# A change to a kernel

A Trainium2 kernel in raw Bass. Each change is traced through the code before it is run; then its result is given, and at the end why.

## The inputs

From the reference program:

~~~python
D_MODEL = 1024
BATCH = 1
SEQ = 2048
DEPTH = 2
DEC_BATCH = 8
DEC_SEQ = 4
PAST_LEN = 2048
PAGE_SIZE = 128
N_AB = (DEPTH + 1) // 2
N_C = DEPTH // 2
EPS = 1e-6
NEG_INF = -1e30
CHUNK = 64
A_HEADS = 8
A_KV_HEADS = 2
A_HEAD_DIM = 64
A_ROPE_DIM = A_HEAD_DIM // 4
ROPE_THETA = 500000.0
IDX_HEADS = 4
IDX_DIM = 64
IDX_ROPE_DIM = IDX_DIM // 4
TOPK_MAX = 256
Q_BLOCK = 128
A_WIDTH = A_HEADS * A_HEAD_DIM
A_KV_WIDTH = A_KV_HEADS * A_HEAD_DIM
IDX_Q_WIDTH = IDX_HEADS * IDX_DIM
B_HEADS = 4
B_QK_DIM = 64
B_V_DIM = 128
B_QK_WIDTH = B_HEADS * B_QK_DIM
B_WIDTH = B_HEADS * B_V_DIM
RET_THETA = 10000.0
C_QK_HEADS = 4
C_V_HEADS = 8
C_QK_DIM = 128
C_V_DIM = 128
C_QK_WIDTH = C_QK_HEADS * C_QK_DIM
C_WIDTH = C_V_HEADS * C_V_DIM
CONV_W = 4
C_CONV_DIM = 2 * C_QK_WIDTH + C_WIDTH
AB_SIZES = (A_WIDTH, A_KV_WIDTH, A_KV_WIDTH, IDX_Q_WIDTH, IDX_DIM, IDX_HEADS, A_WIDTH,
            B_QK_WIDTH, B_QK_WIDTH, B_WIDTH, B_WIDTH)
AB_IN = sum(AB_SIZES)
C_IN = sum(C_SIZES)
def setup_inputs(seed: int = 0) -> dict:
    key = jax.random.key(seed)
    ks = iter(jax.random.split(key, 24))
    def nrm(shape, scale):
        return scale * jax.random.normal(next(ks), shape, F32)
    n_pages = PAST_LEN // PAGE_SIZE
    n_pool = (DEC_BATCH * n_pages * 5) // 4
    page_table = jax.random.permutation(next(ks), n_pool)[:DEC_BATCH * n_pages]
    page_table = page_table.reshape(DEC_BATCH, n_pages).astype(jnp.int32)
    a_log = jnp.log(jax.random.uniform(next(ks), (N_C, C_V_HEADS), F32, 1.0, 16.0))
    dt = jnp.exp(jax.random.uniform(next(ks), (N_C, C_V_HEADS), F32, math.log(1e-3), math.log(1e-1)))
    dt_bias = dt + jnp.log(-jnp.expm1(-dt))
    return {
        'x_prompt': nrm((BATCH, SEQ, D_MODEL), 1.0),
        'x_sample': nrm((DEC_BATCH, DEC_SEQ, D_MODEL), 1.0),
        'cache_k': nrm((N_AB, n_pool, PAGE_SIZE, A_KV_HEADS, A_HEAD_DIM), 1.0),
        'cache_v': nrm((N_AB, n_pool, PAGE_SIZE, A_KV_HEADS, A_HEAD_DIM), 1.0),
        'cache_kidx': nrm((N_AB, n_pool, PAGE_SIZE, IDX_DIM), 1.0),
        'state_ret': nrm((N_AB, DEC_BATCH, B_HEADS, B_QK_DIM, B_V_DIM), 0.3),
        'state_gdn': nrm((N_C, DEC_BATCH, C_V_HEADS, C_QK_DIM, C_V_DIM), 0.1),
        'state_conv': nrm((N_C, DEC_BATCH, CONV_W - 1, C_CONV_DIM), 1.0),
        'page_table': page_table,
        'norm_w': 1.0 + nrm((DEPTH, D_MODEL), 0.02),
        'w_in_ab': nrm((N_AB, D_MODEL, AB_IN), D_MODEL ** -0.5),
        'w_out_ab': nrm((N_AB, AB_OUT, D_MODEL), AB_OUT ** -0.5),
        'gn_ret': 1.0 + nrm((N_AB, B_WIDTH), 0.02),
        'w_in_c': nrm((N_C, D_MODEL, C_IN), D_MODEL ** -0.5),
        'conv_w': nrm((N_C, CONV_W, C_CONV_DIM), CONV_W ** -0.5),
        'a_log': a_log,
        'dt_bias': dt_bias,
        'gdn_norm': 1.0 + nrm((N_C, C_V_DIM), 0.02),
        'w_out_c': nrm((N_C, C_WIDTH, D_MODEL), C_WIDTH ** -0.5),
        'final_norm': 1.0 + nrm((D_MODEL,), 0.02),
    }
def setup_inputs(seed=0):
    import zlib
    import numpy as np
    out = dict(_drawn_inputs(seed))
    spreads = {}
    factors = {'gn_ret': 5.357,
     'gdn_norm': 21.254,
     'final_norm': 8.0,
     'cache_k': 3.282,
     'cache_kidx': 2.733}
    for name, (base, spread) in spreads.items():
        noise = np.random.default_rng([zlib.crc32(name.encode()), seed]).standard_normal(out[name].shape)
        drawn = base * np.exp(spread * noise) if base else spread * noise
        out[name] = __import__('jax').numpy.asarray(drawn.astype(out[name].dtype))
    for name, factor in factors.items():
        out[name] = (out[name] * factor).astype(out[name].dtype)
    return out
~~~

## The kernel

This version passes the check below. Parts that the changes do not touch are left out, as marked.

~~~python
import concourse.bass as bass
from concourse import mybir
from contextlib import ExitStack
import numpy as np
FP = mybir.dt.float32
BF = mybir.dt.bfloat16
I32 = mybir.dt.int32
ALU = mybir.AluOpType
ACT = mybir.ActivationFunctionType
AX = mybir.AxisListType.X
ds = bass.ds
P = 128
D = 1024
KD = D // P
SEQ, DB, DT = 2048, 8, 4
NT = SEQ // P
# ... lines 17 to 36 left out
GROUPS = 4
GT = NT // GROUPS
CH = 512
# ... lines 40 to 42 left out
CC, CIN = 2048, 3088
# ... lines 44 to 84 left out
def after(n):
    return n + START
def link_in(eng, sem):
    n = [0]
    def link(ins=None):
# ... lines 90 to 102 left out
        return pe.matmul(out, src, ident, start=True, stop=True)
# ... lines 104 to 111 left out
        hT = sb("hT", [P, 3, KD, P])
        junk = sb("squares", [P, D])
        pr = sb("pr_out", [P, 2, AW])
        ident = sb("ident0", [P, P])
        nw0 = sb("nw0", [P, KD])
        ssum, rstd, nhalf = sb("ssum0", [P, 2]), sb("rstd0", [P, 2]), sb("nhalf0", [P, 1])
        ptab = sb("ptab0", [1, DB * NPG], I32)
        npool = io["cache_k"].shape[0]
        PT = [ctx.enter_context(nc.psum_tensor("P0T%d" % k, [P, 512], FP)) for k in range(2)]
        PA = [ctx.enter_context(nc.psum_tensor("P0A%d" % k, [P, 512], FP)) for k in range(6)]
# ... lines 122 to 267 left out
                    key_pages(pool, *eighths[t])
# ... lines 269 to 274 stand in the diff
    steps = []
    def add(place, engine, name, *which):
        steps.append((place, engine, name, which))
    for n in range(-4, NT):
# ... lines 279 to 339 left out
        if t >= 0:
# ... lines 341 to 359 left out
# ... lines 360 to 365 stand in the diff
# ... lines 366 to 369 left out
def sample_steps(add):
# ... lines 371 to 389 left out
# ... lines 390 to 395 stand in the diff
    else:
        add(place, "act", "signs", s, k)
        add(place + 1.6, "act", "side", s, k)
        add(place + 3.2, "act", "move", s, k)
def layer0_mixers(nc, io, S):
    ctx = ExitStack()
    with ctx:
        def sb(name, shape, dt=FP):
            return ctx.enter_context(nc.sbuf_tensor(name, shape, dt))
        pra, prb = sb("pra", [P, AW]), sb("prb", [P, ABW - AW])
        hT, wb = sb("hT_ahead", [P, KD, P]), sb("wb", [P, 4, 2, CH])
        kT, ikT = sb("kT", [P, SEQ]), sb("ikT", [P, SEQ])
        vst = sb("vst", [P, NT, P])
        isc = sb("isc", [P, 3, SKEYS])
# ... lines 410 to 413 left out
        ident, cmask = sb("ident", [P, P]), sb("cmask_t", [P, P])
# ... lines 415 to 434 left out
# ... lines 435 to 440 stand in the diff
# ... lines 441 to 451 left out
        def ps(name):
            return ctx.enter_context(nc.psum_tensor(name, [P, 512], FP))
        PX = [ps("PX0"), ps("PX1")]
        PS = [ps("PS0"), ps("PS1")]
        PB = ps("PB")
        PT = [ps("PT0"), ps("PT1")]
        PO = ps("PO")
# ... lines 459 to 463 left out
        COLS = {t: widths(t) for t in range(NT)}
        LAST = {t: len(COLS[t]) - 1 for t in range(NT)}
        PAIRS = [(t, r) for t in range(NT) for r in range(4)]
        def nth(name, *which):
            return after(NTH[(name,) + which])
# ... lines 469 to 481 left out
        def _(pe):
# ... lines 483 to 642 left out
            def turn_o(t):
                pe.wait_ge(S["o_copied"], nth("copy_o", t))
# ... lines 645 to 650 stand in the diff
# ... lines 651 to 664 left out
                elif name == "project":
                    project(*which)
                elif name == "turn_p":
# ... lines 668 to 673 stand in the diff
# ... lines 674 to 681 left out
        def _(act):
# ... lines 683 to 743 left out
            def exponents(t, r):
                act.wait_ge(S["max_ready"], nth("maxima", t, r))
                for a in range(2):
                    row, col = sm[:, 2 * (r % 2) + a, 0:(t + 1) * P], 2 * r + a
                    act.activation(row, row, ACT.Exp, bias=negm[:, t % 2, col:col + 1], scale=HD ** -0.5,
                                   accum_out=rsum[:, t % 2, col:col + 1]).then_inc(S["exp_done"], 1)
# ... lines 750 to 763 left out
            def s_rectify(c):
                w = s_width(c)
                act.wait_ge(S["s_index_ps"], after(c + 1))
                if c >= 2:
                    act.wait_ge(S["s_weight_ps"], after(c - 1))
                act.activation(relu[:, c % 2, 0:w], PS[0][:, 0:w], ACT.Relu, scale=1.0 / 16).then_inc(S["s_relu_done"], 1)
            def copy_o(t):
                act.wait_ge(S["v_done"], nth("times_v", t, 3, LAST[t]))
# ... lines 772 to 777 stand in the diff
# ... lines 778 to 794 left out
                elif name == "keep_b":
                    keep_b(*which)
                elif name == "exp":
# ... lines 798 to 803 stand in the diff
# ... lines 804 to 807 left out
        def _(dve):
            link, fresh = link_in(dve, S["dve_link"])
            def weigh(f, c, j):
                u, w = unit("weigh", f, c, j), COLS[f][c]
                dst = isc[:, f % 3, c * CH:c * CH + w]
# ... lines 813 to 881 left out
                dve.scalar_tensor_tensor(tie, order, need, tie, ALU.is_le, ALU.mult).then_inc(S["ranked"], 1)
# ... lines 883 to 949 left out
                dve.tensor_copy(s_row[:, c * CH:c * CH + w], PS[1][0:SR, 0:w]).then_inc(S["s_scored"], 1)
# ... lines 951 to 1004 left out
            def gn_square(f):
# ... lines 1006 to 1011 stand in the diff
# ... lines 1012 to 1044 left out
                elif name == "s_count":
# ... lines 1046 to 1051 stand in the diff
        def _(pool):
# ... lines 1053 to 1142 left out
                pool.tensor_scalar(s_wsel, s_rep, s_wcol, None, ALU.mult).then_inc(S["s_selected"], 1)
# ... lines 1144 to 1171 left out
        def _(sp):
# ... lines 1173 to 1238 left out
            def store_yb(f):
                sp.wait_ge(S["gn_gated"], nth("gn_gate", f))
                sp.dma_start(io["yab_all"][f * P:(f + 1) * P, 512:1024], yb[:, :]).then_inc(S["yb_stored"], 16)
# ... lines 1242 to 1247 stand in the diff
                elif name == "load_h":
# ... lines 1249 to 1259 left out
                elif name == "s_load":
# ... lines 1261 to 1266 stand in the diff
                    store_ya(*which)
            sp.wait_ge(S["kv_stored"], after(48 * NT))
            sp.wait_ge(S["sample_stored"], after(16))
            sp.wait_ge(S["s_mask_stored"], after(16 * 4 * HB))
# ... lines 1271 to 1276 stand in the diff
    c0_loaded hT_sb hT_stored0 hT_stored1 hT_stored2 idx_kept m_evac m_ps n0_ready pr_stored0 pr_stored1
    ptab0_loaded rstd0_ready ss0_ready value_kept w0_loaded0 w0_loaded1 w0_loaded2 x0_loaded0 x0_loaded1 x0_loaded2 x0_scaled xT_ps"""
LAYER0_SIGNALS = """
    a_gated a_loaded a_out b_copied b_kept b_turned bounded c_loaded causal_ready counted exp_done
    gates_ready gn_centred gn_gated gn_squared gn_summed h_loaded index_ps inverted iw_kept k_copied k_turned
    kdecayed kv_stored mask_ready masked max_ready moved o_copied o_turned over_counted over_ready p_copied p_turned projected
    q_copied q_turned qdecayed ranked relu_done ret_copied ret_masked ret_out_ps ret_state_ps ret_stored
# ... lines 1284 to 1290 stand in the diff
    tanh4 v4_0 v4_1 vm4 vt4 ya4 yab4 yb4 z4_loaded zeroed4 zeroed5"""
# ... lines 1292 to 1298 stand in the diff
    s_raw_ready s_rawT_ps s_cvh_ready s_cvt_ready s_cv_ready s_crow_ps s_crow_ready s_stored"""
# ... lines 1300 to 1304 left out
AHEAD_SIGNALS = """
# ... lines 1306 to 1317 left out
def layer0_samples(nc, io, S):
    ctx = ExitStack()
    with ctx:
        def sb(name, shape, dt=FP):
            return ctx.enter_context(nc.sbuf_tensor(name, shape, dt))
        def ps(name):
            return ctx.enter_context(nc.psum_tensor(name, [P, 512], FP))
# ... lines 1325 to 1340 left out
        ident = sb("ident4", [P, P])
# ... lines 1342 to 1362 left out
        PA = [ps("SA0"), ps("SA1")]
        PS = [ps("SS0"), ps("SS1")]
        PT = [ps("ST0"), ps("ST1")]
# ... lines 1366 to 1713 left out
def layer0_out_and_conv(nc, io, S, ab_all, ident, arena):
    ctx = ExitStack()
    with ctx:
        def sb(name, shape, dt=FP):
            return ctx.enter_context(nc.sbuf_tensor(name, shape, dt))
        def ps(name):
            return ctx.enter_context(nc.psum_tensor(name, [P, 512], FP))
        w_c = sb("w_c", [P, KD, CC])
        w_o = arena[:, W_O:W_CZ].rearrange("p (c d) -> p c d", c=KD)
        w_z = arena[:, W_CZ:Y_T].rearrange("p (c d) -> p c d", c=KD)
        hT = sb("hT2", [P, KD, GT * P])
        rows4 = sb("rows4", [P, 4, D])
        yab, hn, xin, y1 = [rows4[:, i, :] for i in range(4)]
# ... lines 1727 to 1732 left out
        cw = sb("cw", [P, CONV, NBLK])
        nw1 = sb("nw1", [P, KD])
        gn = sb("gn_t", [P, P])
        zg = sb("zg", [P, 512])
        nhalf = sb("nhalf2", [P, 1])
        stat = sb("stat2", [P, 2])
        ssum, rstd = stat[:, 0:1], stat[:, 1:2]
        rep = sb("rep2", [P, SR])
# ... lines 1741 to 1744 left out
        crw = spare[0:3 + DB * 3, :]
# ... lines 1746 to 1749 left out
        kept_rows = space[0:3 + DB * 3, 0:CC]
# ... lines 1751 to 1756 stand in the diff
        PB = [ps("QB0"), ps("QB1")]
# ... lines 1758 to 1761 left out
        cqk, sq, Cc, T, Xs, xtmp, Y = [m[n] for n in ("cqk", "sq", "Cc", "T", "Xs", "xtmp", "Y")]
# ... lines 1763 to 1779 left out
# ... lines 1780 to 1818 stand in the diff
# ... lines 1819 to 1854 left out
            def sample_in():
                sp.wait_ge(S["pre_ready"], after(1))
                for q in range(4):
                    sp.dma_start(s_yab[fold(q), :], io["yab_all"][NEW, 256 * q:256 * q + 256]).then_inc(S["s_yab_loaded"], 16)
                for q in range(4):
                    sp.dma_start(s_xin[fold(q), :], io["x_all"][NEW, 256 * q:256 * q + 256]).then_inc(S["s_x_loaded"], 16)
            def pad_rows():
                empty = io["x_all"][SEQ + SR:ROWS, :]
                for dst in (io["y1_all"][SEQ + SR:ROWS, :], io["zg_all"][SEQ + SR:ROWS, :],
                            io["c_all"][SEQ + SR:ROWS, 0:D], io["c_all"][SEQ + SR:ROWS, D:CC]):
                    sp.dma_start(dst, empty).then_inc(S["pad_stored"], 16)
# ... lines 1866 to 1869 left out
            def sample_z_out():
                sp.wait_ge(S["s_zg_ready"], after(1))
                for q in range(4):
                    sp.dma_start(io["zg_all"][NEW, 256 * q:256 * q + 256], s_zg[fold(q), :]).then_inc(S["s_zg_stored"], 16)
            def sample_rows_out():
                sp.wait_ge(S["s_crow_ready"], after(1))
# ... lines 1876 to 1887 stand in the diff
                    if s:
                        ahead(T, GT - 1 - s if last else 3)
# ... lines 1890 to 1917 stand in the diff
            sp.wait_ge(S["s_zg_stored"], after(64))
            sp.wait_ge(S["s_stored"], after(64))
            for k in range(2):
                sp.wait_ge(S["c_stored%d" % k], after(16 * NBLK // 2 * NT))
# ... lines 1922 to 1937 stand in the diff
                        ins = pe.matmul(PS[n][:, :], yT[:, c, :], w_o[:, c, n * 512:(n + 1) * 512],
                                        start=(c == 0), stop=(c == KD - 1))
                    ins.then_inc(S["y1_ps"], 1)
            def turn_h(T, s):
                pe.wait_ge(S["hn2_ready"], after(T + 1))
                pe.wait_ge(S["hT2_sb"], after(2 * T))
                for u in range(2):
                    for k in range(4):
                        c = 4 * u + k
                        ins = pe.transpose(PB[u][:, k * P:(k + 1) * P], hn[:, c * P:(c + 1) * P], ident[:, :])
                    ins.then_inc(S["hT2_ps"], 1)
            def z_proj(T, s, G, last=False):
# ... lines 1950 to 1957 stand in the diff
                        pe.wait_ge(S["z_free"], after(3 * T + 1))
# ... lines 1959 to 1965 left out
                    if last and n == 1:
# ... lines 1967 to 1979 stand in the diff
# ... lines 1980 to 2076 left out
            def level6_first():
# ... lines 2078 to 2080 left out
                                    start=True, stop=True)
# ... lines 2082 to 2091 stand in the diff
                                            start=(c == 0), stop=(c == KD - 1))
# ... lines 2093 to 2123 left out
                    if b >= 2:
# ... lines 2125 to 2130 left out
                        for s in range(GT):
                            ins = pe.transpose(PA[b % 2][:, s * P:(s + 1) * P], cva[:, b % 2, s * P:(s + 1) * P],
                                               ident[:, :])
# ... lines 2134 to 2148 stand in the diff
                        sample_out_proj()
# ... lines 2150 to 2167 stand in the diff
            pe.wait_ge(S["p6_sb"], after(1))
# ... lines 2169 to 2175 left out
        def _(act):
# ... lines 2177 to 2310 left out
            def ahead(T, s, left):
# ... lines 2312 to 2323 stand in the diff
                    if last and s == GT - 1:
                        sample_squares()
                    z_gate(T, G, last and s == GT - 1)
                blocks(G, last)
                if not last:
# ... lines 2329 to 2344 stand in the diff
                    for k in range(4):
                        c = 4 * u + k
                        h = hT[:, c, s * P:(s + 1) * P]
# ... lines 2348 to 2360 stand in the diff
                act.wait_ge(S["cs_ps"], after(q + 1))
                act.copy(kept_rows[:, q * 512:(q + 1) * 512], PT[q % 2][0:27, :]).then_inc(S["cs_ready"], 1)
        @block.vector
# ... lines 2364 to 2373 stand in the diff
            def z_gate(T):
                for n in range(2):
# ... lines 2376 to 2379 left out
                    dve.wait_ge(S["z_free"], after(3 * T + n + 1))
                    dve.tensor_tensor(zg[:, :].rearrange("p (h d) -> p h d", d=P),
                                      zg[:, :].rearrange("p (h d) -> p h d", d=P),
# ... lines 2383 to 2389 stand in the diff
# ... lines 2390 to 2405 left out
            def sample_conv():
                def taps(k):
                    return s_cw[:, k, :].unsqueeze(2).unsqueeze(3).to_broadcast([P, NBLK, DB, DT])
                def seen(k):
# ... lines 2410 to 2416 stand in the diff
# ... lines 2417 to 2467 left out
            def normed(t):
                dve.wait_ge(S["qk_rs"], after(t + 1))
                dve.wait_ge(S["kt_ready"], after(t))
                dve.wait_ge(S["qkT_ps"], after(2 * t))
                dve.tensor_tensor(qkn, cqk.rearrange("p (h d) -> p h d", d=P),
                                  rs8.unsqueeze(2).to_broadcast([P, GH, P]), ALU.mult).then_inc(S["qkn_ready"], 1)
# ... lines 2474 to 2530 left out
                    dve.tensor_copy(tails[:, b, :], r[:, N:N + 3]).then_inc(S["tail_kept"], 1)
# ... lines 2532 to 2581 left out
            def rows(G, u, b, N):
                dve.wait_ge(S["crow_ps"], after(u + 1))
                dve.wait_ge(S["c_stored%d" % (b % 2)], after(16 * GT * (G * (NBLK // 2) + b // 2)))
                dve.tensor_copy(crow[:, b % 2, 0:N], PA[b % 2][:, 0:N]).then_inc(S["crow_ready"], 1)
# ... lines 2586 to 2602 stand in the diff
            dve.tensor_scalar(cw[:, :, :], cw[:, :, :], 0.5, None, ALU.mult).then_inc(S["const2_ready"], 1)
            dve.tensor_scalar(gn[:, :], gn[:, :], 0.5, None, ALU.mult).then_inc(S["const2_ready"], 1)
# ... lines 2605 to 2618 stand in the diff
# ... lines 2619 to 2723 left out
        cqk, sq, Cc, T, Xs, xtmp, Y = [m[n] for n in ("cqk", "sq", "Cc", "T", "Xs", "xtmp", "Y")]
# ... lines 2725 to 3205 left out
            def normed(t):
                dve.wait_ge(S["qk_rs"], after(t + 1))
                dve.wait_ge(S["kt_ready"], after(t))
                dve.wait_ge(S["qkT_ps"], after(2 * t))
                dve.tensor_tensor(qkn[:, :, :], cqk[:, :].rearrange("p (h d) -> p h d", d=P), col(rs8),
                                  ALU.mult).then_inc(S["qkn_ready"], 1)
# ... lines 3212 to 3428 left out
        ahead = {n: ctx.enter_context(nc.semaphore(n)) for n in AHEAD_SIGNALS.split()}
# ... lines 3430 to 3457 left out
            with nc.sbuf_tensor("ab_all", [P, NT + 1, 16], FP) as ab_all:
# ... lines 3459 to 3504 left out
    io = {}
    for name, a in arrays.items():
        io[name] = nc.dram_tensor(f"in_{name}", a.shape, mybir.dt.from_np(a.dtype), kind="ExternalInput").ap()
    for name, shape in OUTS.items():
        io[name] = nc.dram_tensor(f"out_{name}", shape, FP, kind="ExternalOutput").ap()
# ... lines 3510 to 3519 left out
~~~

## The check

Each version is built for the chip and then run in the instruction-level simulator with its race detector on. The run must end, and the outputs must be finite and agree with the reference within bounds. A version can fail by a data race, a semaphore race, a deadlock, NaN or inf, wrong values, a read of memory that it has not written, or a refusal by the build. The simulator fills memory that was never written with NaN and refuses most reads of bytes that still belong to an earlier tile.

## Change 1, to the kernel above

~~~diff
--- before.py
+++ after.py
@@ -269,6 +269,7 @@
 B_TURN = (1, 2, 0, 3)
 FILL = 4
 TWO_H = 6
+NPRE = 8
 def widths(t):
     return [min(CH, (t + 1) * P - c) for c in range(0, (t + 1) * P, CH)]
 def mixers_order():
@@ -360,6 +361,7 @@
             add(b + 103, "dve", "out_a", t)
             add(b + 104, "sp", "store_ya", t)
     sample_steps(add)
+    out_steps(add)
     steps.sort(key=lambda s: s[0])
     order, nth, count = {}, {}, {}
     for _, engine, name, which in steps:
@@ -390,6 +392,19 @@
     add(-8, "dve", "s_rank")
     for i in range(HB):
         add(60 + 10 * i, "sp", "s_store", i)
+def out_steps(add):
+    add(1292, "sp", "o_weights")
+    for T in range(NPRE):
+        b = 1304.0 + 36.0 * T
+        add(b - 11, "sp", "o_rows", T)
+        add(b - 3, "sp", "o_x", T)
+        for u in range(2):
+            add(b + 6 * u, "pe", "o_turn", T, u)
+            add(b + 6 * u + 1, "act", "o_copy", T, u)
+            for h in range(2):
+                add(b + 12 + 12 * u + 6 * h, "pe", "o_product", T, u, h)
+            add(b + 19.5 + 12 * u, "dve", "o_add", T, u)
+        add(b + 33, "sp", "o_store", T)
 def search_step(add, place, s, k):
     if s % 2 == 0:
         add(place, "dve", "count", s, k)
@@ -435,6 +450,12 @@
         negm, rsum, rinv = sb("negm", [P, 2, AH]), sb("rsum", [P, 2, AH]), sb("rinv", [P, AH])
         iwc = sb("iwc", [P, 2, 4])
         gsum, gsq, grs, nhalf = [sb("gn%d" % i, [P, RH]) for i in range(4)]
+        o_yab, o_x, o_y1 = pra[:, 0:D], prb[:, 0:D], prb[:, D:2 * D]
+        def o_w(c, n):
+            if c < 4:
+                return wb[:, c, n, :]
+            place = (ikT[:, :], isc[:, 1, :])[c // 2 - 2]
+            return place[:, (c % 2) * D + n * CH:(c % 2) * D + (n + 1) * CH]
         s_row = isc[0:SR, 1, :]
         s_halves, s_mid, s_cnt = halves[0:SR, 1, :], mid[0:SR, 1:2], cnt[0:SR, 1:2]
         s_lo, s_hi, s_rng = [lohi[0:SR, 1, i:i + 1] for i in range(3)]
@@ -645,6 +666,29 @@
                 for r in range(4):
                     ins = pe.transpose(PO[:, r * P:(r + 1) * P], oT[:, r * P:(r + 1) * P], ident[:, :])
                 ins.then_inc(S["o_turned"], 1)
+            def o_turn(T, u):
+                pe.wait_ge(S["o_rows_loaded"], after(16 * (T + 1)))
+                if u:
+                    pe.wait_ge(S["oy_copied"], after(2 * T + 1))
+                elif T:
+                    pe.wait_ge(S["o1_ready"], after(2 * T))
+                else:
+                    pe.wait_ge(S["b_kept"], nth("keep_b", NT, 3))
+                for k in range(4):
+                    c = 4 * u + k
+                    ins = pe.transpose(PB[:, k * P:(k + 1) * P], o_yab[:, c * P:(c + 1) * P], ident[:, :])
+                ins.then_inc(S["oy_turned"], 1)
+            def o_product(T, n, h):
+                if h == 0:
+                    if n == 0:
+                        pe.wait_ge(S["oy_copied"], after(2 * T + 2))
+                        pe.wait_ge(S["wo_loaded"], after(16 * KD))
+                    else:
+                        pe.wait_ge(S["o1_ready"], after(2 * T + 1))
+                for c in range(4 * h, 4 * h + 4):
+                    ins = pe.matmul(PB[:, :], hT[:, c, :], o_w(c, n), start=(c == 0), stop=(c == KD - 1))
+                if h:
+                    ins.then_inc(S["o1_ps"], 1)
             for name, which in ORDER["pe"]:
                 if name == "turn_q":
                     turn_q(*which)
@@ -668,6 +712,10 @@
                     turn_p(*which)
                 elif name == "turn_o":
                     turn_o(*which)
+                elif name == "o_turn":
+                    o_turn(*which)
+                elif name == "o_product":
+                    o_product(*which)
                 elif name == "s_turn":
                     s_turn()
                 elif name == "s_blocks":
@@ -772,6 +820,9 @@
                 if t:
                     act.wait_ge(S["o_turned"], nth("turn_o", t - 1))
                 act.copy(oT[:, :], PO[:, :]).then_inc(S["o_copied"], 1)
+            def o_copy(T, u):
+                act.wait_ge(S["oy_turned"], after(2 * T + u + 1))
+                act.copy(hT[:, 4 * u:4 * u + 4, :].rearrange("p c t -> p (c t)"), PB[:, :]).then_inc(S["oy_copied"], 1)
             act.wait_ge(S["c_loaded"], after(16 * 9))
             for name, which in ORDER["act"]:
                 if name == "copy_q":
@@ -798,6 +849,8 @@
                     exponents(*which)
                 elif name == "copy_o":
                     copy_o(*which)
+                elif name == "o_copy":
+                    o_copy(*which)
                 elif name == "s_copy":
                     s_copy(*which)
                 elif name == "s_relu":
@@ -1006,6 +1059,12 @@
                 dve.wait_ge(S["gn_centred"], nth("gn_centre", f))
                 dve.tensor_reduce(gsq[:, :], gq[:, :].rearrange("p (h d) -> p h d", d=RV), AX, ALU.add)\
                    .then_inc(S["gn_squared"], 1)
+            def o_add(T, n):
+                dve.wait_ge(S["o_x_loaded"], after(16 * (T + 1)))
+                dve.wait_ge(S["o1_stored"], after(16 * T))
+                dve.wait_ge(S["o1_ps"], after(2 * T + n + 1))
+                dve.tensor_tensor(o_y1[:, n * CH:(n + 1) * CH], o_x[:, n * CH:(n + 1) * CH], PB[:, :], ALU.add)\
+                   .then_inc(S["o1_ready"], 1)
             dve.wait_ge(S["c_loaded"], after(16 * 9))
             for name, which in ORDER["dve"]:
                 if name == "weigh":
@@ -1046,6 +1105,8 @@
                     s_count(*which)
                 elif name == "s_rank":
                     s_rank()
+                elif name == "o_add":
+                    o_add(*which)
                 else:
                     gn_square(*which)
         @block.gpsimd
@@ -1242,6 +1303,34 @@
             def store_ya(t):
                 sp.wait_ge(S["a_out"], nth("out_a", t))
                 sp.dma_start(io["yab_all"][t * P:(t + 1) * P, 0:512], ya[:, :]).then_inc(S["ya_stored"], 16)
+            def o_weights():
+                sp.wait_ge(S["projected"], nth("project", NT, 3, 3))
+                for c in range(4):
+                    sp.dma_start(wb[:, c, :, :].rearrange("p a w -> p (a w)"), io["w_out_ab"][c * P:(c + 1) * P, :])\
+                      .then_inc(S["wo_loaded"], 16)
+                sp.wait_ge(S["index_ps"], nth("index", NT - 1, LAST[NT - 1], 1))
+                sp.wait_ge(S["ranked"], nth("rank", NT - 3))
+                for c in range(4, KD):
+                    place = (ikT[:, :], isc[:, 1, :])[c // 2 - 2]
+                    sp.dma_start(place[:, (c % 2) * D:(c % 2 + 1) * D], io["w_out_ab"][c * P:(c + 1) * P, :])\
+                      .then_inc(S["wo_loaded"], 16)
+            def o_rows(T):
+                if T == 0:
+                    sp.wait_ge(S["kv_stored"], after(48 * NT))
+                    sp.wait_ge(S["ya_stored"], after(16 * NPRE))
+                    sp.wait_ge(S["yb_stored"], after(16 * NPRE))
+                else:
+                    sp.wait_ge(S["oy_turned"], after(2 * T))
+                sp.dma_start(o_yab, io["yab_all"][T * P:(T + 1) * P, :]).then_inc(S["o_rows_loaded"], 16)
+            def o_x_in(T):
+                if T == 0:
+                    sp.wait_ge(S["sample_stored"], after(16))
+                else:
+                    sp.wait_ge(S["o1_ready"], after(2 * T))
+                sp.dma_start(o_x, io["x_all"][T * P:(T + 1) * P, :]).then_inc(S["o_x_loaded"], 16)
+            def o_store(T):
+                sp.wait_ge(S["o1_ready"], after(2 * T + 2))
+                sp.dma_start(io["y1_all"][T * P:(T + 1) * P, :], o_y1).then_inc(S["o1_stored"], 16)
             for name, which in ORDER["sp"]:
                 if name == "load":
                     load(*which)
@@ -1261,6 +1350,14 @@
                     s_load()
                 elif name == "s_stage":
                     s_stage(*which)
+                elif name == "o_weights":
+                    o_weights()
+                elif name == "o_rows":
+                    o_rows(*which)
+                elif name == "o_x":
+                    o_x_in(*which)
+                elif name == "o_store":
+                    o_store(*which)
                 elif name == "s_store":
                     s_store(*which)
                 else:
@@ -1271,6 +1368,7 @@
             sp.wait_ge(S["ya_stored"], after(16 * NT))
             sp.wait_ge(S["yb_stored"], after(16 * NT))
             sp.wait_ge(S["ret_stored"], after(64))
+            sp.wait_ge(S["o1_stored"], after(16 * NPRE))
 NBLK = CC // P
 CONV = 4
 PROJECT_SIGNALS = """
@@ -1284,7 +1382,8 @@
     ret_updated roped sample_stored scores_ps side_taken signs_sum tanh_done v_done values_kept w_loaded0
     w_loaded1 w_loaded2 w_loaded3 weighed ya_stored yb_stored zeroed
     s_blocks_ps s_bounded s_c_loaded s_copied0 s_copied1 s_index_ps s_mask_ready s_mask_stored s_relu_done s_roped
-    s_rows_loaded s_scored s_selected s_spread_done s_staged0 s_staged1 s_turned s_weight_ps"""
+    s_rows_loaded s_scored s_selected s_spread_done s_staged0 s_staged1 s_turned s_weight_ps
+    o_rows_loaded o_x_loaded oy_turned oy_copied o1_ps o1_ready o1_stored wo_loaded"""
 SAMPLES_SIGNALS = """
     c4_loaded const4 exp4 gr4 gs4 kd4 kt_ps kt_sb new_out nm4 pt4_ps pt4_sb0 pt4_sb1 pv4 q4_ps qbm4 qkb4 qm4
     ra4_ps ra4_sb ro4_ps rope4 rows4_loaded rs4_upd rs_loaded rs_stored s4_mx s4_ps stage0 stage1 su4_ps tails4
@@ -1292,7 +1391,8 @@
 CONV_SIGNALS = """
     blk_ps c2_loaded c_stored0 c_stored1 const2_ready crow_ps crow_ready cs_ps cs_ready cv_ready cv_stored
     cvh_ready cvt_ready hT2_ps hT2_sb hn2_ready pre_kept pre_loaded pre_ps pre_ready raw_ready rstd2_ready
-    ss2_ready tail_kept w2c_loaded w2o_loaded0 w2o_loaded1 w2z_loaded x2_loaded y1_ps y1_ready y1_stored yT_ps
+    ss2_ready tail_kept w2c_loaded0 w2c_loaded1 w2c_loaded2 w2c_loaded3 w2o_loaded0 w2o_loaded1 w2z_loaded0
+    w2z_loaded1 y1_loaded x2_loaded y1_ps y1_ready y1_stored yT_ps
     yT_sb yab2_loaded z_free z_ps zg_ready zg_stored zt_ready
     pad_stored s_yab_loaded s_x_loaded s_yT_ps s_yT_sb s_y1_ps s_y1_ready s_y1_stored s_ss_ready s_sum_ps
     s_mean_ready s_rstd_ready s_hn_ready s_hT_ps s_hT_sb s_z_ps s_zt_ready s_zg_ready s_zg_stored s_raw_ps
@@ -1751,6 +1851,8 @@
         s_raw, s_cva, s_tmp, s_cvt, s_cvo, s_crow = [space[:, 512 * i:512 * i + 512] for i in range(6)]
         s_x = space[:, 3072:3072 + NBLK * DB * (DT + 3)].rearrange("p (b n t) -> p b n t", n=DB, t=DT + 3)
         tails, pre = kept[:, :, 0:3], kept[:, :, 3:27]
+        def y1_of(T):
+            return xin[:, :] if T < NPRE and T % 2 else y1[:, :]
         PA = [ps("QA0"), ps("QA1")]
         PS = [ps("QS0"), ps("QS1")]
         PT = [ps("QT0"), ps("QT1")]
@@ -1780,39 +1882,47 @@
         Z_CUTS = [(0, 512), (512, 1024), (1024, CIN - CC)]
         @block.sync
         def _(sp):
-            for dst, src in ((ident[:, :], io["ident"]), (nw1[:, :], io["norm1_t"]), (gn[:, :], io["gdn_rows"]),
-                             (cw[:, :, :].rearrange("p k b -> p (k b)"), io["conv_t"]), (rep[:, :], io["rep"])):
-                sp.dma_start(dst, src).then_inc(S["c2_loaded"], 16)
-            sp.dma_start(yab[:, :], io["yab_all"][0:P, :]).then_inc(S["yab2_loaded"], 16)
-            sp.dma_start(crw[0:DB * 3, :], io["state_conv"]).then_inc(S["pre_loaded"], 16)
-            for n in range(2):
-                if n:
-                    sp.dma_start(xin[:, :], io["x_all"][0:P, :]).then_inc(S["x2_loaded"], 16)
+            def y1_in(T):
+                if T >= 2:
+                    sp.wait_ge(S["hn2_ready"], after(T - 1))
+                sp.dma_start(y1_of(T), io["y1_all"][T * P:(T + 1) * P, :]).then_inc(S["y1_loaded"], 16)
+            def w_z_in(n):
+                a, b = (0, 512) if n == 0 else (512, CIN - CC)
                 for c in range(KD):
-                    sp.dma_start(w_o[:, c, n * 512:(n + 1) * 512], io["w_out_ab"][c * P:(c + 1) * P, n * 512:(n + 1) * 512])\
-                      .then_inc(S["w2o_loaded%d" % n], 16)
-            for c in range(KD):
-                sp.dma_start(w_z[:, c, :], io["w_in_c"][c * P:(c + 1) * P, CC:CIN]).then_inc(S["w2z_loaded"], 16)
+                    sp.dma_start(w_z[:, c, a:b], io["w_in_c"][c * P:(c + 1) * P, CC + a:CC + b])\
+                      .then_inc(S["w2z_loaded%d" % n], 16)
+            def w_c_in(n):
+                for c in range(KD):
+                    sp.dma_start(w_c[:, c, n * 512:(n + 1) * 512], io["w_in_c"][c * P:(c + 1) * P, n * 512:(n + 1) * 512])\
+                      .then_inc(S["w2c_loaded%d" % n], 16)
+            def w_o_in():
+                for n in range(2):
+                    for c in range(KD):
+                        sp.dma_start(w_o[:, c, n * 512:(n + 1) * 512],
+                                     io["w_out_ab"][c * P:(c + 1) * P, n * 512:(n + 1) * 512])\
+                          .then_inc(S["w2o_loaded%d" % n], 16)
             def rows_in(T):
-                sp.wait_ge(S["yT_ps"], after(2 * T))
-                sp.dma_start(yab[:, :], io["yab_all"][ds(T * P, P), :]).then_inc(S["yab2_loaded"], 16)
+                sp.wait_ge(S["yT_ps"], after(2 * (T - NPRE)))
+                sp.dma_start(yab[:, :], io["yab_all"][T * P:(T + 1) * P, :]).then_inc(S["yab2_loaded"], 16)
             def x_in(T):
-                sp.wait_ge(S["y1_ready"], after(2 * T))
-                sp.dma_start(xin[:, :], io["x_all"][ds(T * P, P), :]).then_inc(S["x2_loaded"], 16)
+                if T == NPRE:
+                    sp.wait_ge(S["hn2_ready"], after(NPRE))
+                sp.wait_ge(S["y1_ready"], after(2 * (T - NPRE)))
+                sp.dma_start(xin[:, :], io["x_all"][T * P:(T + 1) * P, :]).then_inc(S["x2_loaded"], 16)
             def sub_out(T):
-                sp.wait_ge(S["y1_ready"], after(2 * T + 2))
-                sp.dma_start(io["y1_all"][ds(T * P, P), :], y1[:, :]).then_inc(S["y1_stored"], 16)
+                sp.wait_ge(S["y1_ready"], after(2 * (T - NPRE) + 2))
+                sp.dma_start(io["y1_all"][T * P:(T + 1) * P, :], y1[:, :]).then_inc(S["y1_stored"], 16)
             def z_out(T):
                 for k in range(2):
                     sp.wait_ge(S["zg_ready"], after(2 * T + k + 1))
-                    sp.dma_start(io["zg_all"][ds(T * P, P), k * 512:(k + 1) * 512], zg[:, :])\
+                    sp.dma_start(io["zg_all"][T * P:(T + 1) * P, k * 512:(k + 1) * 512], zg[:, :])\
                       .then_inc(S["zg_stored"], 16)
             def blocks(G, sample):
                 for b in range(NBLK):
                     u = NBLK * G + b
                     sp.wait_ge(S["crow_ready"], after(u + 1))
                     for s in range(GT):
-                        sp.dma_start(io["c_all"][ds((G * GT + s) * P, P), b * P:(b + 1) * P],
+                        sp.dma_start(io["c_all"][(G * GT + s) * P:(G * GT + s + 1) * P, b * P:(b + 1) * P],
                                      crow[:, b % 2, s * P:(s + 1) * P]).then_inc(S["c_stored%d" % (b % 2)], 16)
                     if sample and b == 1:
                         sample_z_out()
@@ -1876,12 +1986,15 @@
                 for q in range(4):
                     sp.dma_start(io["c_all"][NEW, 512 * q:512 * q + 512], s_crow[fold(q), :]).then_inc(S["s_stored"], 16)
             def ahead(T, left):
-                if left >= 1:
+                if left >= 1 and T + 1 >= NPRE:
                     sub_out(T + 1)
-                if left >= 2:
+                if left >= 2 and T + 2 >= NPRE:
                     x_in(T + 2)
                 if left >= 3:
-                    rows_in(T + 3)
+                    if T + 3 >= NPRE:
+                        rows_in(T + 3)
+                    else:
+                        y1_in(T + 3)
             def group(G, last):
                 for s in range(GT):
                     T = G * GT + s
@@ -1890,28 +2003,36 @@
                     if last and s == GT - 1:
                         sample_sub_out()
                     z_out(T)
+                    if T == 1:
+                        sample_in()
+                        pad_rows()
                 if last:
                     delta_in()
                 blocks(G, last)
                 if not last:
                     ahead(G * GT + GT, 3)
-            rows_in(1)
-            sub_out(0)
-            x_in(1)
-            rows_in(2)
-            for c in range(KD):
-                sp.dma_start(w_c[:, c, 0:CC], io["w_in_c"][c * P:(c + 1) * P, 0:CC]).then_inc(S["w2c_loaded"], 16)
-            ahead(0, 3)
-            sample_in()
-            pad_rows()
-            with sp.Fori(0, GROUPS - 1) as G:
-                group(G, False)
-            group(GROUPS - 1, True)
+            sp.dma_start(ident[:, :], io["ident"]).then_inc(S["c2_loaded"], 16)
+            y1_in(0)
+            for dst, src in ((nw1[:, :], io["norm1_t"]), (gn[:, :], io["gdn_rows"]),
+                             (cw[:, :, :].rearrange("p k b -> p (k b)"), io["conv_t"]), (rep[:, :], io["rep"])):
+                sp.dma_start(dst, src).then_inc(S["c2_loaded"], 16)
+            w_z_in(0)
+            y1_in(1)
+            w_z_in(1)
+            sp.dma_start(crw[0:DB * 3, :], io["state_conv"]).then_inc(S["pre_loaded"], 16)
+            y1_in(2)
+            w_c_in(0)
+            y1_in(3)
+            for n in range(1, 4):
+                w_c_in(n)
+            w_o_in()
+            for G in range(GROUPS):
+                group(G, G == GROUPS - 1)
             sp.wait_ge(S["cs_ready"], after(4))
             sp.dma_start(io["conv_prompt"], kept_rows[0:3, :]).then_inc(S["cv_stored"], 16)
             sp.dma_start(io["conv_sample"], kept_rows[3:27, :]).then_inc(S["cv_stored"], 16)
             sp.wait_ge(S["cv_stored"], after(32))
-            sp.wait_ge(S["y1_stored"], after(16 * NT))
+            sp.wait_ge(S["y1_stored"], after(16 * (NT - NPRE)))
             sp.wait_ge(S["zg_stored"], after(32 * NT))
             sp.wait_ge(S["pad_stored"], after(64))
             sp.wait_ge(S["s_y1_stored"], after(64))
@@ -1922,16 +2043,18 @@
         @block.tensor
         def _(pe):
             def turn_y(T):
-                pe.wait_ge(S["yab2_loaded"], after(16 * (T + 1)))
-                pe.wait_ge(S["yT_sb"], after(2 * T))
+                pe.wait_ge(S["yab2_loaded"], after(16 * (T - NPRE + 1)))
+                pe.wait_ge(S["yT_sb"], after(2 * (T - NPRE)))
+                if T == NPRE:
+                    pe.wait_ge(S["pre_ready"], after(1))
                 for u in range(2):
                     for k in range(4):
                         c = 4 * u + k
                         ins = pe.transpose(PT[u][:, k * P:(k + 1) * P], yab[:, c * P:(c + 1) * P], ident[:, :])
                     ins.then_inc(S["yT_ps"], 1)
             def out_proj(T):
-                pe.wait_ge(S["yT_sb"], after(2 * T + 2))
-                pe.wait_ge(S["y1_ready"], after(2 * T))
+                pe.wait_ge(S["yT_sb"], after(2 * (T - NPRE) + 2))
+                pe.wait_ge(S["y1_ready"], after(2 * (T - NPRE)))
                 for n in range(2):
                     pe.wait_ge(S["w2o_loaded%d" % n], after(16 * KD))
                     for c in range(KD):
@@ -1950,8 +2073,8 @@
                 pe.wait_ge(S["hT2_sb"], after(2 * T + 2))
                 if s == 0:
                     pe.wait_ge(S["crow_ready"], after(G * NBLK))
-                pe.wait_ge(S["w2z_loaded"], after(16 * KD))
                 for n, (a, b) in enumerate(Z_CUTS):
+                    pe.wait_ge(S["w2z_loaded%d" % min(n, 1)], after(16 * KD))
                     if n < 2:
                         pe.wait_ge(S["z_free"], after(3 * T))
                     else:
@@ -1967,13 +2090,13 @@
                         sample_turn_h()
             def sample_turn_y():
                 pe.wait_ge(S["s_yab_loaded"], after(64))
-                pe.wait_ge(S["yT_sb"], after(2 * NT))
+                pe.wait_ge(S["yT_sb"], after(2 * (NT - NPRE)))
                 for u in range(2):
                     ins = pe.transpose(PT[0][:, u * P:(u + 1) * P], s_yab[:, u * P:(u + 1) * P], ident[:, :])
                 ins.then_inc(S["s_yT_ps"], 1)
             def sample_out_proj():
                 pe.wait_ge(S["s_yT_sb"], after(1))
-                pe.wait_ge(S["y1_ready"], after(2 * NT))
+                pe.wait_ge(S["y1_ready"], after(2 * (NT - NPRE)))
                 for c in range(KD):
                     for q in range(4):
                         ins = pe.matmul(PS[0][fold(q), 0:256], s_yT[:, c, :], w_o[:, c, 256 * q:256 * q + 256],
@@ -2082,10 +2205,10 @@
                 ins.then_inc(S["p6_ps"], 1)
             def blocks(G, sample):
                 N = GT * P
-                pe.wait_ge(S["w2c_loaded"], after(16 * KD))
                 for b in range(NBLK + 2):
                     u = G * NBLK + b
                     if b < NBLK:
+                        pe.wait_ge(S["w2c_loaded%d" % (b // 4)], after(16 * KD))
                         pe.wait_ge(S["raw_ready"], after(u - 1) if b >= 2 else after(G * NBLK))
                         for c in range(KD):
                             ins = pe.matmul(PB[b % 2][:, 0:N], w_c[:, c, b * P:(b + 1) * P], hT[:, c, 0:N],
@@ -2134,15 +2257,31 @@
                         ins.then_inc(S["crow_ps"], 1)
             def ahead(T, s, left):
                 turn_h(T, s)
-                if left >= 1:
+                if left >= 1 and T + 1 >= NPRE:
                     out_proj(T + 1)
-                if left >= 2:
+                if left >= 2 and T + 2 >= NPRE:
                     turn_y(T + 2)
+            def short_ahead(T, s):
+                if s < GT - 1:
+                    turn_h(T + 1, s + 1)
+                if T + 1 >= NPRE:
+                    out_proj(T + 1)
+                if T + 2 >= NPRE:
+                    turn_y(T + 2)
+            def turn_state():
+                pe.wait_ge(S["pre_loaded"], after(16))
+                for b in range(NBLK):
+                    ins = pe.transpose(PT[1][:, b * 24:(b + 1) * 24], crw[0:24, b * P:(b + 1) * P], ident[0:24, 0:24])
+                ins.then_inc(S["pre_ps"], 1)
             def group(G, last):
                 for s in range(GT):
                     T = G * GT + s
-                    if s:
+                    if T < NPRE:
+                        short_ahead(T, s)
+                    elif s:
                         ahead(T, s, GT - 1 - s if last else 3)
+                    if T == 1:
+                        turn_state()
                     if last and s == GT - 2:
                         sample_turn_y()
                     if last and s == GT - 1:
@@ -2150,18 +2289,9 @@
                     z_proj(T, s, G, last and s == GT - 1)
                 blocks(G, last)
             pe.wait_ge(S["c2_loaded"], after(16 * 5))
-            pe.wait_ge(S["pre_loaded"], after(16))
-            for b in range(NBLK):
-                ins = pe.transpose(PT[1][:, b * 24:(b + 1) * 24], crw[0:24, b * P:(b + 1) * P], ident[0:24, 0:24])
-            ins.then_inc(S["pre_ps"], 1)
-            pe.wait_ge(S["pre_ready"], after(1))
-            turn_y(0)
-            out_proj(0)
-            turn_y(1)
-            ahead(0, 0, 3)
-            with pe.Fori(0, GROUPS - 1) as G:
-                group(G, False)
-            group(GROUPS - 1, True)
+            turn_h(0, 0)
+            for G in range(GROUPS):
+                group(G, G == GROUPS - 1)
             pe.wait_ge(S["tail_kept"], after(NBLK * GROUPS))
             pe.wait_ge(S["pre_kept"], after(1))
             pe.wait_ge(S["s_crow_ready"], after(1))
@@ -2312,12 +2442,23 @@
                 sub_back(T, s)
                 if left >= 1:
                     normed(T + 1)
-                if left >= 2:
+                if left >= 2 and T + 2 >= NPRE:
+                    turned_y(T + 2)
+            def short_ahead(T, s):
+                if s < GT - 1:
+                    sub_back(T + 1, s + 1)
+                    if T + 2 < NPRE:
+                        normed(T + 2)
+                if T + 1 >= NPRE:
+                    normed(T + 1)
+                if T + 2 >= NPRE:
                     turned_y(T + 2)
             def group(G, last):
                 for s in range(GT):
                     T = G * GT + s
-                    if s:
+                    if T < NPRE:
+                        short_ahead(T, s)
+                    elif s:
                         ahead(T, s, GT - 1 - s if last else 3)
                     if last and s == GT - 2:
                         sample_turned_y()
@@ -2329,16 +2470,19 @@
                     ahead(G * GT + GT, 0, 3)
             def turned_y(T):
                 for u in range(2):
-                    act.wait_ge(S["yT_ps"], after(2 * T + u + 1))
+                    act.wait_ge(S["yT_ps"], after(2 * (T - NPRE) + u + 1))
                     act.copy(yT[:, 4 * u:4 * u + 4, :].rearrange("p c t -> p (c t)"), PT[u][:, :])\
                        .then_inc(S["yT_sb"], 1)
             def normed(T):
-                act.wait_ge(S["y1_ready"], after(2 * T + 2))
+                if T < NPRE:
+                    act.wait_ge(S["y1_loaded"], after(16 * (T + 1)))
+                else:
+                    act.wait_ge(S["y1_ready"], after(2 * (T - NPRE) + 2))
                 act.wait_ge(S["hT2_ps"], after(2 * T))
-                act.activation(hn[:, :], y1[:, :], ACT.Square, accum_out=ssum).then_inc(S["ss2_ready"], 1)
+                act.activation(hn[:, :], y1_of(T), ACT.Square, accum_out=ssum).then_inc(S["ss2_ready"], 1)
                 act.wait_ge(S["ss2_ready"], after(T + 1))
                 act.wait_ge(S["rstd2_ready"], after(T + 1))
-                act.activation(hn[:, :], y1[:, :], ACT.Copy, scale=rstd).then_inc(S["hn2_ready"], 1)
+                act.activation(hn[:, :], y1_of(T), ACT.Copy, scale=rstd).then_inc(S["hn2_ready"], 1)
             def sub_back(T, s):
                 for u in range(2):
                     act.wait_ge(S["hT2_ps"], after(2 * T + u + 1))
@@ -2348,13 +2492,11 @@
                         ins = act.activation(h, PB[u][:, k * P:(k + 1) * P], ACT.Copy, scale=nw1[:, c:c + 1])
                     ins.then_inc(S["hT2_sb"], 1)
             act.wait_ge(S["c2_loaded"], after(16 * 5))
-            turned_y(0)
             normed(0)
-            turned_y(1)
-            ahead(0, 0, 3)
-            with act.Fori(0, GROUPS - 1) as G:
-                group(G, False)
-            group(GROUPS - 1, True)
+            sub_back(0, 0)
+            normed(1)
+            for G in range(GROUPS):
+                group(G, G == GROUPS - 1)
             act.wait_ge(S["s_zg_stored"], after(64))
             act.wait_ge(S["s_y1_stored"], after(64))
             for q in range(4):
@@ -2364,10 +2506,10 @@
         def _(dve):
             link, fresh = link_in(dve, S["dve_link"])
             def residual(T):
-                dve.wait_ge(S["x2_loaded"], after(16 * (T + 1)))
+                dve.wait_ge(S["x2_loaded"], after(16 * (T - NPRE + 1)))
                 for n in range(2):
-                    dve.wait_ge(S["y1_ps"], after(2 * T + n + 1))
-                    dve.wait_ge(S["y1_stored"], after(16 * T))
+                    dve.wait_ge(S["y1_ps"], after(2 * (T - NPRE) + n + 1))
+                    dve.wait_ge(S["y1_stored"], after(16 * (T - NPRE)))
                     dve.wait_ge(S["hn2_ready"], after(T))
                     dve.tensor_tensor(y1[:, n * 512:(n + 1) * 512], xin[:, n * 512:(n + 1) * 512], PS[n][:, :],
                                       ALU.add).then_inc(S["y1_ready"], 1)
@@ -2383,7 +2525,7 @@
                                       gn[:, :].unsqueeze(1).to_broadcast([P, 4, P]), ALU.mult)\
                        .then_inc(S["zg_ready"], 1)
                 dve.wait_ge(S["z_ps"], after(3 * T + 3))
-                dve.tensor_copy(ab_all[:, ds(T, 1), :], PA[0][:, 0:16].unsqueeze(1)).then_inc(S["z_free"], 1)
+                dve.tensor_copy(ab_all[:, T, :], PA[0][:, 0:16]).then_inc(S["z_free"], 1)
             def sample_residual():
                 dve.wait_ge(S["s_x_loaded"], after(64))
                 dve.wait_ge(S["s_y1_ps"], after(1))
@@ -2410,7 +2552,7 @@
                     return s_x[:, :, :, k:k + DT]
                 av = s_cva.rearrange("p (b n t) -> p b n t", n=DB, t=DT)
                 tv = s_tmp.rearrange("p (b n t) -> p b n t", n=DB, t=DT)
-                dve.wait_ge(S["y1_stored"], after(16 * NT))
+                dve.wait_ge(S["y1_stored"], after(16 * (NT - NPRE)))
                 dve.tensor_copy(s_cw[:, :, :].rearrange("p k (u q) -> p k u q", u=4),
                                 cw[:, :, :].rearrange("p k (q u) -> p k u q", u=4))
                 for u in range(4):
@@ -2586,17 +2728,23 @@
             def group(G, last):
                 for s in range(GT):
                     T = G * GT + s
-                    if s and not (last and s == GT - 1):
+                    if s and T + 1 >= NPRE and not (last and s == GT - 1):
                         residual(T + 1)
                     if last and s == GT - 1:
                         sample_residual()
                         sample_mean()
                     z_gate(T)
+                    if T == 1:
+                        keep_state()
                 if last:
                     sample_turned_h()
                 blocks(G, last)
-                if not last:
+                if not last and G * GT + GT + 1 >= NPRE:
                     residual(G * GT + GT + 1)
+            def keep_state():
+                dve.wait_ge(S["pre_ps"], after(1))
+                dve.tensor_copy(pre, PT[1][:, 0:NBLK * 24].rearrange("p (b t) -> p b t", t=24)).then_inc(S["pre_ready"], 1)
+                dve.wait_ge(S["pre_ready"], after(1))
             dve.memset(nhalf[:, :], -0.5).then_inc(S["const2_ready"], 1)
             dve.memset(tails, 0.0).then_inc(S["const2_ready"], 1)
             dve.wait_ge(S["c2_loaded"], after(16 * 5))
@@ -2605,14 +2753,8 @@
             dve.memset(ab_all[:, NT, :], 0.0).then_inc(S["const2_ready"], 1)
             dve.memset(s_stat[:, :], 0.0).then_inc(S["const2_ready"], 1)
             dve.wait_ge(S["const2_ready"], after(6))
-            dve.wait_ge(S["pre_ps"], after(1))
-            dve.tensor_copy(pre, PT[1][:, 0:NBLK * 24].rearrange("p (b t) -> p b t", t=24)).then_inc(S["pre_ready"], 1)
-            dve.wait_ge(S["pre_ready"], after(1))
-            residual(0)
-            residual(1)
-            with dve.Fori(0, GROUPS - 1) as G:
-                group(G, False)
-            group(GROUPS - 1, True)
+            for G in range(GROUPS):
+                group(G, G == GROUPS - 1)
         @block.gpsimd
         def _(pool):
             link, fresh = link_in(pool, S["pool_link"])
~~~

### Trace

1. Hunks in order.
- Planner: `NPRE = 8`, `out_steps` adds o_weights, o_rows, o_x, o_turn, o_copy, o_product, o_add, o_store for tiles 0 to 7, at places 1292 onward.
- Mixer buffers: `o_yab` over `pra`, `o_x`/`o_y1` over `prb`, `o_w` over `wb`, `ikT`, `isc[:,1]`; `hT` and bank `PB` are reused.
- Mixer engines: new PE, ACT, DVE and SP functions, eight new semaphores, a final wait on `o1_stored`.
- Conv signals: `w2c_loaded` split in four, `w2z_loaded` in two, `y1_loaded` added.
- Conv buffers: `y1_of(T)` is `xin` for odd T below 8, otherwise `y1`.
- Conv SP, PE, ACT, DVE: tiles 0 to 7 load y1 instead of computing it; counters are rebased by NPRE; Fori becomes a Python loop; state transposes move to T == 1.

2. Do the aliases fit? AB_SIZES up to the index heads give 512+128+128+256+64+4 = 1092, and the rest is 512+256+256+512+512 = 2048. With `pra` at AW and `prb` at ABW - AW, which matches those two groups, `pra[:, 0:1024]` and `prb[:, 1024:2048]` fit. AW itself is on a line left out. `wb[:, c]` is 2 by 512 and takes one 1024-wide weight row; `o_w(c, n)` for c = 4..7 picks ikT for 4 and 5, isc[:,1] for 6 and 7, matching the DMA's `c // 2 - 2`. The shapes agree.

3. Are the old contents finished with? `o_weights` waits `nth("project", NT, 3, 3)`, the last index product of tile 15, and `rank` of tile 13, the last tile with f % 3 == 1. `o_rows(0)` follows on SP and also waits `kv_stored` 48*NT. `o_x_in(0)` waits `sample_stored`. Whether other left-out readers of `pra` or `prb` remain cannot be seen.

4. PB in the mixers, T=0: o_turn u=0 waits `keep_b(NT,3)`; copy 0; u=1 waits `oy_copied` 1; copy 1; product n=0 waits 2; o_add 0 sets `o1_ready` 1; product n=1 waits 1; add 1 sets 2. T=1 u=0 waits `o1_ready` 2. T=7 u=0 waits 14, the adds of tiles 0 to 6. Every change of engine on the bank has a wait. Products h=0 and h=1 form one group, opened at c == 0 and closed at c == 7; nothing of these steps touches PB in between.

5. DMA counters in the mixers. Load T+1 of `o_yab` waits `oy_turned` 2T+2, whose turn waited load T in full. Load T+1 of `o_x` waits `o1_ready` 2T+2, after `o_x_loaded` 16(T+1). Store T+1 waits adds that waited `o1_stored` 16(T+1). `wo_loaded` is only awaited at its total, 128. So each of these semaphores has one DMA in flight, or a wait for the full sum.

6. Conv order, first trips. ACT: normed(0), sub_back(0), normed(1). PE: turn_h(0), then short_ahead(0) turns tile 1. SP: y1_in(0), constants, w_z_in(0), y1_in(1), w_z_in(1), state, y1_in(2) waiting `hn2_ready` 1, w_c_in(0), y1_in(3) waiting 2. normed(1) needs `hT2_ps` 2, from turn_h(0). No cycle appears.

7. The crossover at tile 8. rows_in(8) comes from ahead(5), x_in(8) from ahead(6) with `hn2_ready` 8, which frees xin from tile 7. PE T=6 turns y 8, T=7 runs out_proj(8); ACT T=6 copies it and T=7 norms 8; DVE at T=7 runs residual(8), at group end residual(9). Rebased waits start at 0. PE's `ahead` for the next group lies in lines left out, as does SP's call at s > 0. The printed pieces pair up.

8. State move. turn_state writes PT[1] at T=1, keep_state copies it after z_gate(1), and turn_y(8) waits `pre_ready` before PT is reused. SP's sample_in follows z_out(1) and waits `pre_ready`. This closes in the printed order.

9. Now `y1_loaded`, by the test of step 5. Writer: `sp.dma_start(y1_of(T), ...).then_inc(S["y1_loaded"], 16)`, with a wait only `if T >= 2`. Reader: `act.wait_ge(S["y1_loaded"], after(16 * (T + 1)))`. Is load 0 complete before load 1 is issued? Between them SP issues four constant DMAs and eight w_z DMAs, none followed by a wait. So both are in flight on one semaphore.

10. What can meet the wait for 16 in normed(0)? Each DMA adds its 16 as up to sixteen separate +1s from engines that finish independently. The DMA page of the Trainium skill states that completion is not FIFO per issuing engine, and that two in-flight DMAs sharing a semaphore can let the earlier wait pass on the later one's increments, asking one semaphore per in-flight slot. Unless another wait of ACT covers load 0, some of load 1's +1s can therefore stand in for missing ones of load 0, and `y1` can be read early.

11. Does another wait in normed(0) close it? ACT first waits `c2_loaded` 80, on another semaphore; the ident DMA precedes y1_in(0) and the other four follow it on the same queue, all over 128 partitions and so on the same 16 engines. By the DMA page each engine's increment lands only after that engine's earlier writes, so this total covers load 0. `hT2_ps` at 0 is met already.

12. Later trips. y1_in(2) waits `hn2_ready` 1, so normed(0) has finished, yet load 1 may still be in flight; the wait for 32 in normed(1) can then be met partly by load 2. y1_in(3) waits `hn2_ready` 2, while load 2 may be in flight: the same for 48. The pattern repeats through all eight tiles. By contrast `w2z_loaded0/1` and `w2c_loaded0..3` were split so that each is awaited only at its total.

13. Weighing. The mixer half looks ordered where it is printed, and the tile arithmetic of the conv half holds. The double-buffered y1 loads share one counter with intermediate waits, independent of any left-out line. The race detector should report that a wait on `y1_loaded` can be met by different DMAs' increments; the early read of y1 is its consequence. The main remaining risk is an unseen reader of a reused mixer buffer, which would show up earlier as a data race. The forecast is a semaphore race.

Verdict before the run: it fails with a semaphore race (chance of passing: 10 in 100).

### Result

The version failed with a semaphore race.

~~~text
SemaphoreRace: Activation (I-25308) waits for semaphore $132 signal32 >= 33, which can be met by SP (I-22503) (incremented it to 33) and also by SP (I-22514) (incremented it to 49): on hardware the wait may pass after either.
~~~

## Trying a fix

Steps 9 to 12 found this fault. `signal32` is `y1_loaded`; the wait for 33 fits `normed(1)`, met by load 1 (33) or by load 2 (49), likely with `START` at 1. The shared counter in `y1_in` sets it off. Each buffer needs its own counter, since loads T and T+2 are already ordered through `hn2_ready`.

~~~diff
--- before.py
+++ after.py
@@ -1393,5 +1393,5 @@
     cvh_ready cvt_ready hT2_ps hT2_sb hn2_ready pre_kept pre_loaded pre_ps pre_ready raw_ready rstd2_ready
     ss2_ready tail_kept w2c_loaded0 w2c_loaded1 w2c_loaded2 w2c_loaded3 w2o_loaded0 w2o_loaded1 w2z_loaded0
-    w2z_loaded1 y1_loaded x2_loaded y1_ps y1_ready y1_stored yT_ps
+    w2z_loaded1 y1_loaded0 y1_loaded1 x2_loaded y1_ps y1_ready y1_stored yT_ps
     yT_sb yab2_loaded z_free z_ps zg_ready zg_stored zt_ready
     pad_stored s_yab_loaded s_x_loaded s_yT_ps s_yT_sb s_y1_ps s_y1_ready s_y1_stored s_ss_ready s_sum_ps
@@ -1886,5 +1886,5 @@
                 if T >= 2:
                     sp.wait_ge(S["hn2_ready"], after(T - 1))
-                sp.dma_start(y1_of(T), io["y1_all"][T * P:(T + 1) * P, :]).then_inc(S["y1_loaded"], 16)
+                sp.dma_start(y1_of(T), io["y1_all"][T * P:(T + 1) * P, :]).then_inc(S["y1_loaded%d" % (T % 2)], 16)
             def w_z_in(n):
                 a, b = (0, 512) if n == 0 else (512, CIN - CC)
@@ -2476,5 +2476,5 @@
             def normed(T):
                 if T < NPRE:
-                    act.wait_ge(S["y1_loaded"], after(16 * (T + 1)))
+                    act.wait_ge(S["y1_loaded%d" % (T % 2)], after(16 * (T // 2 + 1)))
                 else:
                     act.wait_ge(S["y1_ready"], after(2 * (T - NPRE) + 2))
~~~

Load T+2 is issued after `hn2_ready` T+1, hence after `normed(T)` waited for all of load T on the same counter. Tiles 0, 2, 4, 6 count to 64 on one name, tiles 1, 3, 5, 7 on the other, so no wait can be met by a later load. The conv phase uses one more signal name. The main risk is a second fault in the crossover at tile 8 or in left-out lines, hidden until now; a pass is more likely than not. Chance of passing: 72 in 100.

The patched version passed the check.

The pass confirms that a counter per buffer removes the reported race and that no second fault shows in the simulator; the patched version was not run on a chip. The patch cures the fault: `normed(T)` still waits for its own load, now on a count that no later load can fill. It adds no wait and gives up no overlap, so two loads can still be in flight. It costs one more signal name in the conv phase.

## Why change 1 failed

Deciding rule, from the message and the Trainium skill's DMA page: a wait that a later DMA's increments can fill does not show that the earlier DMA landed. Before the change, `x_in(T)` waited on `y1_ready`, so `residual` had awaited the previous load in full.

A chip could be harmed too: that page records stale partitions. Here `y1` or `xin` could be squared and scaled before it landed (not run).

The trace in hindsight. Steps 9 to 12 decided it. Step 12 names the pair reported: "the wait for 32 in normed(1) can then be met partly by load 2". Steps 9 and 10 lead with loads 0 and 1. The message does not name that pair.

Step 12, "The pattern repeats through all eight tiles", is false: `normed(7)` waits 128, the sum of all eight loads, so no later load can fill that wait.

Step 7 says SP's call at s > 0 lies in lines left out. It is printed: `if s:` then `ahead(T, GT - 1 - s if last else 3)`.

Steps 2, 3 and 7 rest partly on unseen lines. The patched version's pass shows no race from the reused mixer buffers in the simulator.

To carry over. When several DMAs count on one semaphore, check for each wait below the final total that the increments of every later DMA on it are ordered after that wait, or after the increments that the wait counts. With two buffers, waiting for the buffer's previous reader covers only the load two back.
